# A change to a kernel

A Trainium2 kernel in Tile. Each change is traced through the code before it is run; then its result is given, and at the end why.

## The inputs

From the reference program:

~~~python
D_MODEL = 1024
BATCH = 1
SEQ = 512
DEPTH = 1
W_BRANCH = D_MODEL
N_BRANCH = 3
POOL_WINDOWS = (2, 4, 8, 16)
N_POOL_GROUPS = len(POOL_WINDOWS)
POOL_GROUP = W_BRANCH // N_POOL_GROUPS
SHORT_CONV = 3
CONFORMER_CONV = 31
LN_EPS = 1e-5
ALPHA = (2 * DEPTH) ** 0.25
BETA = (8 * DEPTH) ** -0.25
SPLIT_SIZES = (
    W_BRANCH, W_BRANCH,
    W_BRANCH, W_BRANCH, W_BRANCH, W_BRANCH,
    W_BRANCH, W_BRANCH, W_BRANCH,
    N_BRANCH * D_MODEL,
)
IN_COLS = int(sum(SPLIT_SIZES))
SPLIT_IDX = [int(v) for v in np.cumsum(SPLIT_SIZES)[:-1]]
DEPTH_2 = 2
HEAD_DIM = 64
DIL_PAIRS = ((128, 1), (512, 4), (2048, 16))
N_DIL_GROUPS = len(DIL_PAIRS)
DIL_HEADS_PER_GROUP = 4
DIL_HEADS = N_DIL_GROUPS * DIL_HEADS_PER_GROUP
SB_HEADS = 4
DIL_WIDTH = DIL_HEADS * HEAD_DIM
SB_WIDTH = SB_HEADS * HEAD_DIM
DIL_OUT_WIDTH = DIL_HEADS_PER_GROUP * HEAD_DIM
N_BRANCHES = 2
IN_COLS_2 = 3 * DIL_WIDTH + 3 * SB_WIDTH + N_BRANCHES * D_MODEL
D_FF = 2816
CONV_WIDTH = 3
def setup_inputs(seed=0):
    out = dict(first_inputs(seed))
    for name, value in second_inputs(seed + 1).items():
        if name != "x":
            out[name + "_2"] = value
    return out
def setup_inputs(seed=0):
    import zlib
    import numpy as np
    out = dict(_drawn_inputs(seed))
    spreads = {}
    factors = {'b_ada': 8.0,
     'b_in': 8.0,
     'pool_scale': 8.0,
     'sc_b': 51.368,
     'cf_b': 8.0,
     'cf_ln_g': 33.461,
     'cf_ln_b': 64.0,
     'b_gate_2': 2.682,
     'conv_b_2': 4.078}
    for name, (base, spread) in spreads.items():
        noise = np.random.default_rng([zlib.crc32(name.encode()), seed]).standard_normal(out[name].shape)
        drawn = base * np.exp(spread * noise) if base else spread * noise
        out[name] = __import__('jax').numpy.asarray(drawn.astype(out[name].dtype))
    for name, factor in factors.items():
        out[name] = (out[name] * factor).astype(out[name].dtype)
    return out
~~~

## The kernel

This version passes the check below. Parts that the changes do not touch are left out, as marked.

~~~python
import math
from collections import deque
from contextlib import ExitStack
import concourse.bass as bass
import concourse.tile as tile
from concourse import mybir
from concourse._compat import with_exitstack
F32 = mybir.dt.float32
F32R = mybir.dt.float32r
I32 = mybir.dt.int32
AF = mybir.ActivationFunctionType
ALU = mybir.AluOpType
AX = mybir.AxisListType
P = 128
D = 1024
S = 512
KT = D // P
HD = 64
DFF = 2816
FT = DFF // P
FH = FT // 2
N_CONV = 31
EPS = 1e-5
ALPHA = 2.0 ** 0.25
NEG = -1e30
SCALE = HD ** -0.5
POOL_W = (2, 4, 8, 16)
INV_FREQ = (1.0, 0.1939227432012558, 0.03760603070259094, 0.007292664609849453,
            0.0014142135623842478, 0.00027424818836152554, 5.3182957344688475e-05,
            1.0313385246263351e-05)
NST = 6
TWO_PI = 2.0 * math.pi
# ... lines 33 to 35 left out
MAGIC = 1.5 * 2.0 ** 23
R_MAX = 3.1415925
VEC = {}
# ... lines 39 to 47 left out
NVEC = _n
CST = {}
# ... lines 50 to 57 left out
NCST = _n
class Chunk:
    def __init__(self, src, split=True):
        self.src, self.do_split = src, split
        self.w = src.shape[1]
        self.raw = self.hi = self.lo = None
class Job:
    def __init__(self, run, chunks=(), epi=None, dve=0.0, pe=0.0, mid=None, ahead=2):
        self.run, self.chunks, self.epi, self.dve, self.pe, self.mid = run, chunks, epi, dve, pe, mid
        self.ahead = ahead
@with_exitstack
def hybrid_stack_kernel(ctx: ExitStack, tc: tile.TileContext, a, out):
    nc = tc.nc
    pe, dve, act, pool, sync = nc.tensor, nc.vector, nc.scalar, nc.gpsimd, nc.sync
    const = ctx.enter_context(tc.tile_pool(name="const", bufs=1))
    sl = ctx.enter_context(tc.tile_pool(name="sl", bufs=51))
    pd = ctx.enter_context(tc.tile_pool(name="pd", bufs=12))
    wraw = ctx.enter_context(tc.tile_pool(name="wraw", bufs=4))
    wsp = ctx.enter_context(tc.tile_pool(name="wsp", bufs=6))
    tiny = ctx.enter_context(tc.tile_pool(name="tiny", bufs=2))
    psp = ctx.enter_context(tc.tile_pool(name="psp", bufs=8, space=bass.MemoryType.PSUM))
    def slot(name="s", dt=F32):
        return sl.tile([P, S], dt, tag="s", name=name)
    def pslot(name="p"):
        return pd.tile([P, S + 32], F32, tag="p", name=name)
    def bank(name="ps"):
        return psp.tile([P, S], F32, tag="ps", name=name)
    vec = const.tile([P, NVEC], F32, name="vec")
    cst = const.tile([P, NCST], F32, name="cst")
    ones = const.tile([P, P], F32, name="ones")
    mean = const.tile([P, P], F32, name="mean")
    small = const.tile([P, 4], F32, name="small")
    modc = const.tile([P, 24], F32, name="modc")
    cact = const.tile([P, 8], F32, name="cact")
    cosT = const.tile([P, S], F32, name="cosT")
    sinT = const.tile([P, S], F32, name="sinT")
    plane = const.tile([P, KT, S], F32, name="plane")
    def vcol(name, j=0):
        c = VEC[name] + j
        return vec[:, c:c + 1]
    def cs(name, lo=0, hi=None):
        o, w = CST[name]
        return cst[:, o + lo:o + (w if hi is None else hi)]
    eps_c, one_c, hpi_c = small[:, 0:1], small[:, 1:2], small[:, 2:3]
    ident = cs("ident")
    def split_x(src, scale=None, name="x"):
        hi = slot(name + "h", F32R)
        lo = slot(name + "l", F32R)
        if scale is None:
            act.activation(hi, src, AF.Copy)
            dve.tensor_tensor(lo, src, hi.bitcast(F32), op=ALU.subtract)
        else:
            act.activation(hi, src, AF.Copy, scale=scale)
            dve.scalar_tensor_tensor(lo, src, scale, hi.bitcast(F32), op0=ALU.mult, op1=ALU.subtract)
        return hi, lo
    def rstd_from(ms_ps, name="R"):
        r = slot(name)
        act.activation(r, ms_ps, AF.Sqrt, bias=eps_c)
        dve.reciprocal(r, r)
        return r
    jobs = []
    bg = deque()
    state = {"credit": 0.0}
    def dma_chunk(c):
        c.raw = wraw.tile([P, 1024], F32, tag="raw", name="raw")
        sync.dma_start(c.raw[:, :c.w], c.src)
    def split_chunk(c):
        if not c.do_split:
            return
        c.hi = wsp.tile([P, 1024], F32R, tag="w", name="whi")
        c.lo = wsp.tile([P, 1024], F32R, tag="w", name="wlo")
        act.activation(c.hi[:, :c.w], c.raw[:, :c.w], AF.Copy)
        dve.tensor_tensor(c.lo[:, :c.w], c.raw[:, :c.w], c.hi[:, :c.w].bitcast(F32), op=ALU.subtract)
    def run_bg(flush=False):
        while bg and (flush or state["credit"] > 0):
            if bg[0][0] == "lag":
                if flush or bg[0][1] <= 0:
                    bg.popleft()
                    continue
                break
            cost, fn = bg.popleft()
            fn()
            state["credit"] -= cost
    def run_jobs():
        order, last = [], []
        seen = set()
        for j in jobs:
            for c in j.chunks:
                if id(c) not in seen:
                    seen.add(id(c))
                    order.append(c)
            last.append(len(order))
        nd = ns = 0
        for j, need in zip(jobs, last):
            while nd < min(len(order), need + 3):
                dma_chunk(order[nd])
                nd += 1
            while ns < need:
                split_chunk(order[ns])
                ns += 1
            j.run()
            while ns < min(len(order), need + j.ahead):
                split_chunk(order[ns])
                ns += 1
            if j.mid:
                j.mid()
            state["credit"] = min(state["credit"] + j.pe - j.dve, 4000.0)
            if bg and bg[0][0] == "lag":
                bg[0] = ("lag", bg[0][1] - 1)
            run_bg()
            if j.epi:
                j.epi()
    def gemm(chunks, xs, epi, dve_ns=0.0, mid=None, n_k=None, cols=None, t0=0, t1=S, tag="gm"):
        box = {}
        def run():
            ps = bank(tag)
            box["ps"] = ps
            x = xs()
            seq, low = [], []
            k = 0
            for c in chunks:
                offs = cols if cols is not None else [i * P for i in range(c.w // P)]
                for o in offs:
                    hi, lo = x[k]
                    seq.append((c.hi[:, o:o + P], hi))
                    seq.append((c.hi[:, o:o + P], lo))
                    low.append((c.lo[:, o:o + P], hi))
                    k += 1
            seq += low
            for i, (w, v) in enumerate(seq):
                pe.matmul(ps[:, t0:t1], w, v[:, t0:t1], start=(i == 0), stop=(i == len(seq) - 1))
        n = n_k or sum(c.w // P for c in chunks)
        if cols is not None:
            n = len(cols) * len(chunks)
        new = sum(c.w for c in chunks) * 1.13 if cols is None else 0.0
        j = Job(run, chunks, lambda: epi(box.pop("ps")), dve=dve_ns + new, pe=n * 3 * 216.0, mid=mid)
        jobs.append(j)
        return j
    def group(chunks, per, xs, n_m, epi, before=None, tag="gr"):
        box = {}
        n_k = per * len(chunks)
        def run(ci):
            c = chunks[ci]
            for kk in range(per):
                k = ci * per + kk
                if before:
                    before(k)
                xh, xl = xs(k)
                for m in range(n_m):
                    if k == 0:
                        box[m] = bank(tag)
                    o = (kk * n_m + m) * P
                    pe.matmul(box[m], c.hi[:, o:o + P], xh, start=(k == 0), stop=False)
                    pe.matmul(box[m], c.lo[:, o:o + P], xh, start=False, stop=False)
                    pe.matmul(box[m], c.hi[:, o:o + P], xl, start=False, stop=(k == n_k - 1))
        def end():
            for m in range(n_m):
                epi(box.pop(m), m)
        return [Job(lambda ci=ci: run(ci), (c,), end if ci == len(chunks) - 1 else None,
                    dve=c.w * 1.13, pe=per * n_m * 3 * 216.0) for ci, c in enumerate(chunks)]
    def step(fn, pe_ns=0.0, dve_ns=0.0, chunks=(), ahead=2):
        jobs.append(Job(fn, chunks, None, dve=dve_ns, pe=pe_ns, ahead=ahead))
    def add_bg(cost, fn):
        bg.append((cost, fn))
    T = {}
    def start():
        xn = []
        for i in range(4):
            t = wsp.tile([P, D], F32, tag="w", name="xn")
            sync.dma_start(t, a["x"][i * P:(i + 1) * P, :])
            xn.append(t)
        act.dma_start(cst[:, 0:P], a["cst"][:, 0:P])
        act.dma_start(vec, a["vec"])
        dve.memset(ones, 1.0)
        dve.memset(mean, 1.0 / D)
        dve.memset(eps_c, EPS)
        dve.memset(one_c, 1.0)
        dve.memset(hpi_c, math.pi / 2)
        act.activation(cact, vec[:, VEC["c"]:VEC["c"] + 8], AF.Silu)
        mv = tiny.tile([P, 4, 2], F32, tag="mv", name="mv")
        rs = tiny.tile([P, 4], F32, tag="rs", name="rs")
        nm = tiny.tile([P, 4], F32, tag="nm", name="nm")
        turned = []
        def evacuate():
            for h, (i, ps) in enumerate(turned):
                (act.copy if h else dve.tensor_copy)(
                    plane[:, 4 * h:4 * h + 4, i * P:(i + 1) * P], ps.rearrange("p (k t) -> p k t", k=4))
            turned.clear()
        for i in range(4):
            st = tiny.tile([P, 2, 6], F32, tag="st", name="st")
            for h in range(2):
                dve.bn_stats(st[:, h], xn[i][:, h * S:(h + 1) * S])
            dve.bn_aggr(mv[:, i], st)
            act.activation(rs[:, i:i + 1], mv[:, i, 1:2], AF.Sqrt, bias=eps_c)
            dve.reciprocal(rs[:, i:i + 1], rs[:, i:i + 1])
            dve.scalar_tensor_tensor(nm[:, i:i + 1], mv[:, i, 0:1], -1.0, rs[:, i:i + 1],
                                     op0=ALU.mult, op1=ALU.mult)
            act.activation(xn[i], xn[i], AF.Identity, bias=nm[:, i:i + 1], scale=rs[:, i:i + 1])
            evacuate()
            for h in range(2):
                ps = bank("xtp")
                for q in range(4):
                    k = 4 * h + q
                    pe.transpose(ps[:, q * P:(q + 1) * P], xn[i][:, k * P:(k + 1) * P], ident)
                turned.append((i, ps))
        evacuate()
    def late_loads():
        act.dma_start(cst[:, P:], a["cst"][:, P:])
        posi = sl.tile([P, S], I32, tag="s", name="posi")
        act.dma_start(posi, a["pos"].to_broadcast([P, S]))
        T["posi"] = posi
    def ada_acc(parts, n):
        accs = [tiny.tile([P, 256], F32, tag="acc", name="acc", bufs=4) for _ in parts]
        for kt in range(4):
            for acc, (w, k0) in zip(accs, parts):
                c = cact[:, k0 + kt:k0 + kt + 1]
                if kt == 0:
                    dve.tensor_scalar(acc[:, :n], w[:, kt], c, None, op0=ALU.mult)
                else:
                    dve.scalar_tensor_tensor(acc[:, :n], w[:, kt], c, acc[:, :n], op0=ALU.mult, op1=ALU.add)
        return accs
    def ada_col(accs, ps, o, lo):
        for i, acc in enumerate(accs):
            pe.matmul(ps[:, o:o + 64], acc[:, lo:lo + P], ones[:, 0:64], start=(i == 0), stop=(i == len(accs) - 1))
    def mod_block(k):
        parts = [(c.raw.rearrange("p (k n) -> p k n", k=4), 4 * i) for i, c in enumerate(ada[k])]
        accs = ada_acc(parts, 256)
        ps = bank("mod")
        ada_col(accs, ps, 0, 0)
        ada_col(accs, ps, 64, P)
        dve.tensor_tensor(modc[:, k:k + 1], ps[:, 0:1], vcol("b_ada", k), op=ALU.add)
        dve.scalar_tensor_tensor(modc[:, 8 + k:9 + k], ps[:, 64:65], 1.0, vcol("b_ada", 8 + k),
                                 op0=ALU.add, op1=ALU.add)
        u = plane[:, k]
        act.activation(u, u, AF.Identity, bias=modc[:, k:k + 1], scale=modc[:, 8 + k:9 + k])
        hi, lo = slot("uh", F32R), slot("ul", F32R)
        act.activation(hi, u, AF.Copy)
        pool.tensor_tensor(lo, u, hi.bitcast(F32), op=ALU.subtract)
        T.setdefault("u", {})[k] = (hi, lo)
    ada = [[Chunk(a["w_ada"][k, i], split=False) for i in range(2)] for k in range(KT)]
    ada_g = [Chunk(a["w_ada_g"][k], split=False) for k in range(KT)]
    wst = [Chunk(a["w_start"][k]) for k in range(KT)]
    sps = {}
    def start_k(k, lo, hi):
        c = wst[k]
        xh, xl = T["u"][k]
        for m in range(lo, hi):
            if k == 0:
                sps[m] = bank("st")
            w = slice(m * P, (m + 1) * P)
            pe.matmul(sps[m], c.hi[:, w], xh, start=(k == 0), stop=False)
            pe.matmul(sps[m], c.lo[:, w], xh, start=False, stop=False)
            pe.matmul(sps[m], c.hi[:, w], xl, start=False, stop=(k == KT - 1))
    xs_u = lambda: [T["u"][k] for k in range(KT)]
    def first_gemm(m, epi, dve_ns):
        gemm([Chunk(a["w_in"][m])], xs_u, epi, dve_ns, tag=f"in{m}")
    A_V, A_G, B_B, B_C, B_H, B_G, C_A, C_B, C_G, MRG = (0, 8, 16, 24, 32, 40, 48, 56, 64, 72)
    step(start, ahead=1)
    step(lambda: mod_block(0), chunks=ada[0], ahead=1)
    for k in range(KT):
        step(lambda k=k: start_k(k, 0, 4), chunks=(wst[k],), ahead=1)
        if k + 1 < KT:
            step(lambda k=k: mod_block(k + 1), chunks=ada[k + 1], ahead=1)
        step(lambda k=k: start_k(k, 4, NST), ahead=1)
    step(late_loads)
    sg = {}
    def epi_cb(ps, t):
        sg[t] = slot("sg")
        act.activation(sg[t], ps, AF.Sigmoid, bias=vcol("b_in", C_B + t))
    gp = {}
    def epi_ca(ps, t):
        g = pslot("g")
        gp[t] = g
        dve.memset(g[:, 0:N_CONV - 1], 0.0)
        dve.scalar_tensor_tensor(g[:, N_CONV - 1:N_CONV - 1 + S], ps, vcol("b_in", C_A + t), sg.pop(t),
                                 op0=ALU.add, op1=ALU.mult)
        queue_conv(t)
    hc = {}
    def queue_conv(t):
        def tap(j):
            g = gp[t]
            src = g[:, j:j + S]
            w = vcol("cf_w", j * 8 + t)
            if j == 0:
                hc[t] = slot("hc")
                dve.tensor_scalar(hc[t], src, w, vcol("cf_b", t), op0=ALU.mult, op1=ALU.add)
            else:
                dve.scalar_tensor_tensor(hc[t], src, w, hc[t], op0=ALU.mult, op1=ALU.add)
            if j == N_CONV - 1:
                del gp[t]
# ... lines 348 to 350 left out
    def csum(t):
        if t == 1:
            T["cs"] = slot("cs")
            dve.tensor_tensor(T["cs"], hc[0], hc[1], op=ALU.add)
        elif t > 1:
            dve.tensor_tensor(T["cs"], T["cs"], hc[t], op=ALU.add)
        if t == KT - 1:
            queue_cln()
    def queue_cln():
        bg.append(("lag", 1))
        def mu():
            ps = bank("mu")
            pe.matmul(ps, mean, T.pop("cs"), start=True, stop=True)
            T["cmu"] = slot("cmu")
            act.copy(T["cmu"], ps)
        add_bg(0.0, mu)
        def center(t):
            dve.tensor_tensor(hc[t], hc[t], T["cmu"], op=ALU.subtract)
            q = slot("q")
            act.activation(q, hc[t], AF.Square)
            if t == 0:
                T["cv"] = q
            else:
                dve.tensor_tensor(T["cv"], T["cv"], q, op=ALU.add)
            if t == KT - 1:
                T.pop("cmu")
        for t in range(KT):
            add_bg(1204.0, lambda t=t: center(t))
        bg.append(("lag", 1))
        def rs():
            ps = bank("var")
            pe.matmul(ps, mean, T.pop("cv"), start=True, stop=True)
            T["cr"] = rstd_from(ps, "cr")
        add_bg(3269.0, rs)
        def norm(t):
            dve.tensor_tensor(hc[t], hc[t], T["cr"], op=ALU.mult)
        for t in range(KT):
            add_bg(602.0, lambda t=t: norm(t))
    for m in range(NST):
        step(lambda m=m: epi_cb(sps.pop(m), m))
# ... lines 391 to 394 left out
    def rope1():
# ... lines 396 to 405 left out
        act.activation(cosT, k1, AF.Sin, bias=hpi_c, scale=-1.0)
        dve.tensor_scalar(sinT, sinT, cs("sgn"), None, op0=ALU.mult)
    step(rope1, dve_ns=5000.0)
    gacc = {}
    def gate_acc(j):
        w = ada_g[j].raw.rearrange("p (k n) -> p k n", k=8)
        gacc[j] = ada_acc([(w[:, 0:4], 0), (w[:, 4:8], 4)], P)
    def gate_col(j):
        ps = bank("mod")
        ada_col(gacc.pop(j), ps, 0, 0)
        dve.tensor_tensor(modc[:, 16 + j:17 + j], ps[:, 0:1], vcol("b_ada", 16 + j), op=ALU.add)
    y = {}
    pooled, ag = {}, {}
    def epi_av(ps, t):
# ... lines 420 to 434 left out
        tt = tiny.tile([P, 16], F32, tag="tt", name="tt")
# ... lines 436 to 438 left out
    def epi_ag(ps, t):
        ag[t] = slot("ag")
        act.activation(ag[t], ps, AF.Silu, bias=vcol("b_in", A_G + t))
    def epi_ya(ps, t):
        z = slot("ya")
        dve.scalar_tensor_tensor(z, ps, vcol("pool_scale", t), ag.pop(t), op0=ALU.mult, op1=ALU.mult)
        y[t] = split_x(z, name="y")
    pw = [Chunk(a["pool_w"][i]) for i in range(2)]
    def pool_jobs(g):
        for mt in range(2):
            t = 2 * g + mt
            o = ((g % 2) * 2 + mt) * 256
            gemm([pw[g // 2]], lambda g=g: [pooled[2 * g], pooled[2 * g + 1]],
                 lambda ps, t=t: epi_ya(ps, t), 1300.0, cols=[o, o + P], tag="pool")
# ... lines 453 to 471 left out
    def epi_mrg(ps, b, t):
        gm[b, t] = slot("gm")
        act.activation(gm[b, t], ps, AF.Sigmoid, bias=vcol("b_in", MRG + 8 * b + t))
    def epi_br(ps, b, t):
        if b == 0:
            macc[t] = slot("macc")
            dve.tensor_tensor(macc[t], ps, gm.pop((b, t)), op=ALU.mult)
            return
        g = gm.pop((b, t))
        dve.tensor_tensor(g, ps, g, op=ALU.mult)
        dve.tensor_tensor(macc[t], macc[t], g, op=ALU.add)
        if b == 2:
            mx[t] = split_x(macc.pop(t), name="m")
    xs_y = lambda: [y[k] for k in range(KT)]
    def mrg(b, t):
        first_gemm(MRG + 8 * b + t, lambda ps: epi_mrg(ps, b, t), 0.0)
    def br(b, t):
        gemm([Chunk(a["w_branch"][b * 8 + t])], xs_y, lambda ps: epi_br(ps, b, t), 1300.0, tag=f"br{b}")
# ... lines 490 to 495 left out
    def epi_bc(ps, t):
        bt["c", t] = slot("bc")
        act.activation(bt["c", t], ps, AF.Identity, bias=vcol("b_in", B_C + t))
# ... lines 499 to 508 left out
    def epi_bb(ps, t):
        z = bt["z", t]
        dve.scalar_tensor_tensor(z, ps, vcol("b_in", B_B + t), z, op0=ALU.add, op1=ALU.mult)
    def epi_bg(ps, t):
        g = slot("bg")
        act.activation(g, ps, AF.Silu, bias=vcol("b_in", B_G + t))
        z = bt.pop(("z", t))
        dve.tensor_tensor(z, z, g, op=ALU.mult)
        y[t] = split_x(z, name="y")
# ... lines 518 to 528 left out
    cg = {}
    def epi_cg(ps, t):
        cg[t] = slot("cg")
        act.activation(cg[t], ps, AF.Silu, bias=vcol("b_in", C_G + t))
    for t in range(KT):
        first_gemm(C_G + t, lambda ps, t=t: epi_cg(ps, t), 0.0)
    def y_c(t):
        h = hc.pop(t)
        act.activation(h, h, AF.Silu, bias=vcol("cf_ln_b", t), scale=vcol("cf_ln_g", t))
        g = cg.pop(t)
        dve.tensor_tensor(g, h, g, op=ALU.mult)
        y[t] = split_x(g, name="y")
    def y_c_all():
        run_bg(flush=True)
        for t in range(KT):
            y_c(t)
    mrg(2, 0)
    jobs[-1].mid = y_c_all
    for t in range(1, KT):
        mrg(2, t)
    for t in range(KT):
        br(2, t)
    x = {t: plane[:, t] for t in range(KT)}
    hx = {}
    rms = {}
    def warm_sqrt():
        act.activation(small[:, 3:4], eps_c, AF.Sqrt)
    def accumulate(box, key, v):
        if key not in box:
            box[key] = v
        elif (key, "n") not in box:
            s = slot(key)
            dve.tensor_tensor(s, box[key], v, op=ALU.add)
            box[key], box[key, "n"] = s, True
        else:
            dve.tensor_tensor(box[key], box[key], v, op=ALU.add)
    def take(box, key):
        box.pop((key, "n"), None)
        return box.pop(key)
    def load_x():
        for t in range(KT):
            pool.dma_start(x[t], a["xT"][t])
    def d_sums(t):
        accumulate(T, "d1", x[t])
        q = slot("q")
        act.activation(q, x[t], AF.Square)
        accumulate(T, "d2", q)
    def pilot():
        ps = bank("pilot")
        pe.matmul(ps, mean, take(T, "zs"), start=True, stop=True)
        T["c"] = slot("c")
        act.activation(T["c"], ps, AF.Copy, scale=4.0)
# ... lines 581 to 603 left out
    def rms_add(t, lo=0, hi=S):
        q = slot("q")
        act.activation(q[:, lo:hi], x[t][:, lo:hi], AF.Square)
        accumulate(rms, "acc", q) if hi - lo == S else accumulate_part(lo, hi, q)
    def accumulate_part(lo, hi, q):
        if ("acc", lo) not in rms:
            rms["acc", lo] = q
        else:
            s = rms["acc", lo]
            dve.tensor_tensor(s[:, lo:hi], s[:, lo:hi], q[:, lo:hi], op=ALU.add)
    def rms_done():
        ps = bank("ms")
        pe.matmul(ps, mean, take(rms, "acc"), start=True, stop=True)
        rms["R"] = rstd_from(ps)
    def new_h(t, gain):
        hx[t] = split_x(x[t], scale=gain, name="h")
# ... lines 620 to 632 left out
        act.activation(m2, m2, AF.Sqrt, bias=eps_c)
        T["r"] = slot("r")
        dve.reciprocal(T["r"], m2)
    def ln_tile(t):
        dve.tensor_tensor(x[t], x[t], T["mu"], op=ALU.subtract)
        dve.tensor_tensor(x[t], x[t], T["r"], op=ALU.mult)
        act.activation(x[t], x[t], AF.Identity, bias=vcol("ln_b", t), scale=vcol("ln_g", t))
        new_h(t, vcol("norm_mix", t))
        rms_add(t)
    step(ln_stats)
    xs_h = lambda: [hx[k] for k in range(KT)]
    SWAP = [(i + 8) % 16 if i < 16 else i for i in range(32)]
    def mix_layer(l):
        qk, V, L = {}, {}, {}
        W = a["w_qk"]
        def tables():
            rms_done()
            L["R"] = rms.pop("R")
            L["C"], L["S"] = slot("C"), slot("S")
            dve.tensor_tensor(L["C"], cosT, L["R"], op=ALU.mult)
            dve.tensor_tensor(L["S"], sinT, L["R"], op=ALU.mult)
        def rcols():
            ps = bank("rc")
            r = L["R"]
            for i in range(4):
                pe.transpose(ps[:, i * 32:(i + 1) * 32], r[0:32, i * P:(i + 1) * P], ident[0:32, 0:32])
                pe.transpose(ps[:, P + i * 32:P + (i + 1) * 32], r[0:32, i::4], ident[0:32, 0:32])
            rc = tiny.tile([P, 8], F32, tag="rcol", name="rcol")
            dve.tensor_copy(rc, ps[:, 0:256:32])
            L["rc"] = rc
        def epi_rope(ps, name):
            q0 = slot("q0")
            act.copy(q0, ps)
            q1 = slot("q1")
            dve.stream_shuffle(q1, q0, SWAP)
            dve.tensor_tensor(q1, q1, L["S"], op=ALU.mult)
            dve.tensor_tensor(q0, ps, L["C"], op=ALU.mult)
            dve.tensor_tensor(q0, q0, q1, op=ALU.add)
            qk[name] = q0
        def epi_s(ps, name):
            z = slot("sq")
            if name[0] == "sq":
                dve.scalar_tensor_tensor(z, ps, SCALE, L["R"], op0=ALU.mult, op1=ALU.mult)
            else:
                dve.tensor_tensor(z, ps, L["R"], op=ALU.mult)
            qk[name] = z
        base = {"dq": 0, "dk": 6, "sq": 12, "sk": 14}
        idx = {}
        def qk_job(nm, mid=None):
            m = base[nm[0]] + nm[1]
            rope = nm[0][0] == "d"
            gemm([Chunk(W[l * 16 + m])], xs_h,
                 (lambda ps: epi_rope(ps, nm)) if rope else (lambda ps: epi_s(ps, nm)),
                 2500.0 if rope else 660.0, mid=mid, tag="qk")
            idx[nm] = len(jobs) - 1
        pair0 = [(v, m) for m in (0, 2, 4) for v in ("dq", "dk")]
        if l == 0:
            jobs.extend(group([Chunk(a["w_qk0"][k]) for k in range(KT)], 1, lambda k: hx[k], 6,
                              lambda ps, m: epi_rope(ps, pair0[m]), before=ln_tile, tag="qk0"))
            jobs[-1].mid = tables
            idx["dk", 4] = len(jobs) - 1
            qk_job(("sq", 0), rcols)
        else:
            for n, nm in enumerate(pair0):
                qk_job(nm, tables if n == 0 else (rcols if n == 3 else None))
            qk_job(("sq", 0))
        qk_job(("sk", 0))
        vps = {}
        def v_run(s, ci, c):
            for i in range(4):
                if ci == 0:
                    vps[s, i] = bank("v")
                for kk in range(2):
                    k = 2 * ci + kk
                    hi, lo = hx[k]
                    tk = slice(i * P, (i + 1) * P) if s == 0 else slice(i, S, 4)
                    o = slice(kk * S, (kk + 1) * S)
                    pe.matmul(vps[s, i], hi[:, tk], c.hi[:, o], start=(k == 0), stop=False)
                    pe.matmul(vps[s, i], hi[:, tk], c.lo[:, o], start=False, stop=False)
                    pe.matmul(vps[s, i], lo[:, tk], c.hi[:, o], start=False, stop=(k == KT - 1))
        def v_epi(s):
            for i in range(4):
                V[s, i] = slot("V")
                act.activation(V[s, i], vps.pop((s, i)), AF.Copy, scale=L["rc"][:, 4 * s + i:4 * s + i + 1])
        for s in range(2):
            for ci in range(4):
                c = Chunk(a["w_v"][(l * 2 + s) * 4 + ci])
                jobs.append(Job(lambda s=s, ci=ci, c=c: v_run(s, ci, c), (c,),
                                (lambda s=s: v_epi(s)) if ci == 3 else None, dve=1130.0, pe=5184.0))
            idx["V", s] = len(jobs) - 1
        for nm in [(v, m) for m in (1, 3, 5) for v in ("dq", "dk")] + [("sq", 1), ("sk", 1)]:
            qk_job(nm)
        gate = {}
        def epi_gate(ps, m):
            gate[m] = slot("ga")
            dve.tensor_tensor(gate[m], ps, L["R"], op=ALU.mult)
        for m in range(16):
            gemm([Chunk(a["w_gate"][l * 16 + m])], xs_h, lambda ps, m=m: epi_gate(ps, m), 660.0, tag="gate")
        end = len(jobs)
        st, Pm, PT, AT, acc, oT, sT = {}, {}, {}, {}, {}, {}, {}
        def stats(pr):
            if pr not in st:
                st[pr] = tiny.tile([P, 2, 2, 2, 4], F32, tag="own", name="own")
            return st[pr]
        def d_score(h, side, b):
# ... lines 738 to 742 left out
            mxt = tiny.tile([P, 2], F32, tag="mxt", name="mxt", bufs=4)
# ... lines 744 to 767 left out
            nb = tiny.tile([P, 2], F32, tag="nb", name="nb", bufs=4)
# ... lines 769 to 776 left out
        def d_exchange(pr):
            own = stats(pr)
            oth = tiny.tile([P, 2, 2, 2, 4], F32, tag="oth", name="oth")
            ps = bank("ex")
            tmp = tiny.tile([P, 2, 4, 4, 4], F32, tag="tmp", name="tmp")
# ... lines 782 to 786 left out
            red = tiny.tile([P, 2, 4, 4], F32, tag="red", name="red")
# ... lines 788 to 794 left out
            w = tiny.tile([P, 5, 2, 2, 4], F32, tag="wx", name="wx")
# ... lines 796 to 804 left out
            f = tiny.tile([P, 2, 2, 4], F32, tag="f", name="f")
            dve.tensor_tensor(f, w[:, 1], w[:, 3], op=ALU.mult)
            st[pr, "f"] = f
        def d_turn(h, side, b):
            f = st[h // 2, "f"]
            s = Pm[h, side, b]
            for ii in range(2):
                i = 2 * b + ii
                lo = ii * 256 + (P if (side == 0 and i == 0) else 0)
                hi = ii * 256 + 256
                dve.tensor_scalar(s[:, lo:hi], s[:, lo:hi], f[:, side, h % 2, i:i + 1], None, op0=ALU.mult)
# ... lines 816 to 886 left out
        PLACE = {0: (0, 0), 1: (1, 0), 3: (1, 3 * P), 2: (2, 0)}
# ... lines 888 to 914 left out
        place = {}
        def put(j, fn):
            place.setdefault(j, []).append(fn)
# ... lines 918 to 927 left out
        def put_stick(h, j):
            put(j, lambda: [s_score(h, i) for i in (0, 1)])
            put(j + 1, lambda: s_score(h, 2))
            put(j + 2, lambda: s_score(h, 3))
            put(j + 4, lambda: s_trans(h))
            put(max(j + 6, idx["V", 0] + 1), lambda: s_pv(h))
# ... lines 934 to 938 left out
        for j, fns in place.items():
            job = jobs[j]
            old = job.mid
            def mid(fns=fns, old=old):
                if old:
                    old()
                for f in fns:
                    f()
            job.mid = mid
            job.pe += 1500.0 * len(fns)
        def sig_gates():
            for m in [v for t in range(8) for v in (t, 8 + t)]:
                act.activation(gate[m], gate[m], AF.Sigmoid, bias=vcol("b_gate", l * 16 + m))
        step(sig_gates)
        mixed = {}
        def proj(t, pa, pb):
            box = {}
            def run():
                hx.clear()
                for nm, c, src in (("a", pa, oT), ("b", pb, sT)):
                    ps = bank("pj")
                    box[nm] = ps
                    o = (t % 4) * 256
                    seq = []
                    for k in range(2):
                        w = slice(o + k * P, o + (k + 1) * P)
                        hi, lo = src[k]
                        seq += [(c.hi[:, w], hi), (c.hi[:, w], lo), (c.lo[:, w], hi)]
                    for i, (wt, v) in enumerate(seq):
                        pe.matmul(ps, wt, v, start=(i == 0), stop=(i == 5))
            def epi():
                ga, gb = gate.pop(t), gate.pop(8 + t)
                dve.tensor_tensor(ga, box.pop("a"), ga, op=ALU.mult)
                dve.tensor_tensor(gb, box.pop("b"), gb, op=ALU.mult)
                dve.tensor_tensor(ga, ga, gb, op=ALU.add)
                mixed[t] = split_x(ga, name="mi")
            jobs.append(Job(run, (pa, pb), epi, dve=2500.0, pe=2600.0))
        def epi_wo(ps, t):
            dve.tensor_tensor(x[t], ps, x[t], op=ALU.add)
            new_h(t, vcol("norm_ffn", l * 8 + t))
            rms_add(t)
        grp = group([Chunk(a["w_out2g"][l * 4 + i]) for i in range(4)], 2, lambda k: mixed[k], 4, epi_wo, tag="wog")
        def wo(t):
            gemm([Chunk(a["w_out2"][l * 8 + t])], lambda: [mixed[k] for k in range(KT)],
                 lambda ps: epi_wo(ps, t), 2000.0, tag="wo2")
        for half in range(2):
            pa, pb = Chunk(a["w_pa"][l * 2 + half]), Chunk(a["w_pb"][l * 2 + half])
            for t in range(4 * half, 4 * half + 4):
                proj(t, pa, pb)
                if t in (3, 5, 7):
                    jobs.append(grp[(t - 3) // 2])
        wo(4)
        jobs.append(grp[3])
        for t in (5, 6, 7):
            wo(t)
    def ffn_layer(l):
        f, L = {}, {}
        ca = {}
        def ready():
            rms_done()
            L["R"] = rms.pop("R")
# ... lines 1000 to 1002 left out
            dve.tensor_tensor(b[:, 2:2 + S], ps, L["R"], op=ALU.mult)
# ... lines 1004 to 1010 left out
            dve.tensor_tensor(z, z, L["R"], op=ALU.mult)
            ca[t] = z
        def epi_b(ps, t):
            z = ca.pop(t)
            dve.tensor_tensor(z, ps, z, op=ALU.mult)
            f[t] = split_x(z, name="f")
        def up(t):
            gemm([Chunk(a["w_up"][l * 44 + t])], xs_h, lambda ps: epi_a(ps, t), 2700.0,
                 mid=ready if t == 0 else None, tag="upa")
            gemm([Chunk(a["w_up"][l * 44 + FT + t])], xs_h, lambda ps: epi_b(ps, t), 1300.0, tag="upb")
        def down(part, lo=0, hi=S):
            last = l == 1 and part == 1
            def epi(ps, t):
                v = x[t][:, lo:hi]
                dve.tensor_tensor(v, ps[:, lo:hi], v, op=ALU.add)
                if part == 1:
                    if l == 0:
                        new_h(t, vcol("norm_mix", 8 + t))
                    rms_add(t, lo, hi)
                    if last:
                        act.activation(v, v, AF.Copy, scale=vcol("norm_final", t))
                        if t == KT - 1:
                            warm_sqrt()
            for t in range(KT):
                o = part * FH * P
                cks = [Chunk(a["w_down"][l * 8 + t][:, o:o + 768]),
                       Chunk(a["w_down"][l * 8 + t][:, o + 768:o + FH * P])]
                gemm(cks, lambda: [f[part * FH + k] for k in range(FH)], lambda ps, t=t: epi(ps, t),
                     2000.0 if part else 660.0, tag=f"down{part}", t0=lo, t1=hi)
                if part == 1 and t == 0 and lo == 0:
                    jobs[-1].mid = hx.clear
                if last and t == 0 and lo > 0:
                    jobs[-1].mid = lambda: finish(0, lo)
        for t in range(FH + 2):
            up(t)
        down(0)
        def drop():
            for k in range(FH):
                f.pop(k)
        step(drop)
        for t in range(FH + 2, FT):
            up(t)
        if l == 0:
            down(1)
        else:
            down(1, 0, S // 2)
            down(1, S // 2, S)
    def finish(lo, hi):
        ps = bank("ms")
        pe.matmul(ps[:, lo:hi], mean, rms.pop(("acc", lo))[:, lo:hi], start=True, stop=True)
        r = slot("R")
        act.activation(r[:, lo:hi], ps[:, lo:hi], AF.Sqrt, bias=eps_c)
        dve.reciprocal(r[:, lo:hi], r[:, lo:hi])
        for t in range(KT):
            v = x[t][:, lo:hi]
            (pool if t in (1, 4) else dve).tensor_tensor(v, v, r[:, lo:hi], op=ALU.mult)
            (sync if t % 2 else act).dma_start(out[t][:, lo:hi], v)
    for l in range(2):
        mix_layer(l)
        ffn_layer(l)
    step(lambda: finish(S // 2, S))
    with tc.manual_schedule():
        run_jobs()
def _consts():
    import numpy as np
    c = np.zeros((P, NCST), np.float32)
    def put(name, v):
        o, w = CST[name]
        c[:, o:o + w] = np.asarray(v, np.float32).reshape(P, w)
    i = np.arange(P)
    t, s = i[:, None], i[None, :]
    put("ident", np.eye(P))
    put("m0", np.concatenate([np.where(s >= t, 0.0, NEG), np.where(s <= t, 0.0, NEG)], 1))
    put("m12", np.concatenate([np.where(s <= t, 0.0, NEG),
                               np.where((s <= t) & ((t - s) % 4 == 0), 0.0, NEG)], 1))
    put("keep", np.where(s < t, 1.0, 0.0))
    put("drop", np.where(s < t, 0.0, NEG))
    sel, selp = np.zeros((P, 4, P)), np.zeros((P, 4, P))
    for u in range(P):
        for r in range(4):
            sel[4 * (u % 32) + r, r, u] = 1.0
    for q in range(P):
        for j in range(4):
            selp[32 * j + q // 4, j, q] = 1.0
    put("sel", sel)
    put("selp", selp)
    put("bm", (i[:, None] // 32 == np.arange(4)[None]) * 1.0)
    put("bmp", (i[:, None] % 4 == np.arange(4)[None]) * 1.0)
    lane = i % HD
    put("freq", np.where(lane < 16, np.array(INV_FREQ, np.float32)[lane % 8], 0.0))
    put("sgn", np.where(lane < 8, -1.0, np.where(lane < 16, 1.0, 0.0)))
    put("rc", np.tile(1.0 / np.arange(1, 17, dtype=np.float64), (P, 1)))
    return c
def _tiles(w):
    k, m = w.shape
    return w.reshape(k // P, P, m // P, P).transpose(2, 1, 0, 3).reshape(m // P, P, k)
def kernel(**inputs):
# ... lines 1108 to 1112 left out
    def cols(v):
        return v.reshape(-1, P).T
    vec = cat([cols(g[n]) for n in (
        "c", "b_ada", "b_in", "pool_scale", "sc_w", "sc_b", "cf_w", "cf_b", "cf_ln_g", "cf_ln_b",
        "ln_g", "ln_b", "norm_mix_2", "b_gate_2", "norm_ffn_2", "conv_w_2", "conv_b_2", "norm_final_2")], 1)
# ... lines 1118 to 1120 left out
    def chunks4(w):
        return w.reshape(2, P, 2, 4, P).transpose(2, 1, 3, 0, 4).reshape(2, P, 1024)
    def chunks_v(w):
        return w.reshape(4, 2, P, S).transpose(0, 2, 1, 3).reshape(4, P, 1024)
    pw = g["pool_w"][0].reshape(2, 2, 2, P, 2, P).transpose(0, 3, 1, 4, 2, 5).reshape(2, P, 1024)
    arrays = {
        "x": x,
        "xT": x.T.reshape(KT, P, S),
        "pos": g["positions_2"].reshape(1, S),
        "vec": vec,
        "cst": _consts(),
        "w_ada": g["w_ada"][0][:, :2 * D].reshape(2, 4, P, 2, KT, P).transpose(4, 0, 2, 1, 3, 5).reshape(KT, 2, P, 1024),
        "w_ada_g": _tiles(g["w_ada"][0][:, 2 * D:]),
        "w_start": c_b.reshape(KT, P, NST * P),
        "w_in": _tiles(w_in),
        "pool_w": pw,
# ... lines 1137 to 1143 left out
        "w_gate": cat([_tiles(w2[l][:, 3072:5120]) for l in range(2)]),
# ... lines 1145 to 1152 left out
    a = {n: nc.dram_tensor(f"in_{n}", v.shape, mybir.dt.from_np(v.dtype), kind="ExternalInput").ap()
         for n, v in arrays.items()}
    out = nc.dram_tensor("out_0", (KT, P, S), F32, kind="ExternalOutput").ap()
# ... lines 1156 to 1161 left out
~~~

## The check

Each version is built for the chip and then run in the instruction-level simulator with its race detector on. The run must end, and the outputs must be finite and agree with the reference within bounds. A version can fail by a data race, a semaphore race, a deadlock, NaN or inf, wrong values, a read of memory that it has not written, or a refusal by the build. The simulator fills memory that was never written with NaN and refuses most reads of bytes that still belong to an earlier tile. Tile gives a tile its slot at its first write; tiles of one tag take their slots in the order in which the code first writes them, while other ready work may be reordered; a deadlock over slots is found when the kernel is built.

## Change 1, to the kernel above

~~~diff
--- before.py
+++ after.py
@@ -64,16 +64,16 @@
 class Job:
     def __init__(self, run, chunks=(), epi=None, dve=0.0, pe=0.0, mid=None, ahead=2):
         self.run, self.chunks, self.epi, self.dve, self.pe, self.mid = run, chunks, epi, dve, pe, mid
-        self.ahead = ahead
+        self.ahead, self.loads = ahead, 3
 @with_exitstack
 def hybrid_stack_kernel(ctx: ExitStack, tc: tile.TileContext, a, out):
     nc = tc.nc
     pe, dve, act, pool, sync = nc.tensor, nc.vector, nc.scalar, nc.gpsimd, nc.sync
     const = ctx.enter_context(tc.tile_pool(name="const", bufs=1))
-    sl = ctx.enter_context(tc.tile_pool(name="sl", bufs=51))
+    sl = ctx.enter_context(tc.tile_pool(name="sl", bufs=47))
     pd = ctx.enter_context(tc.tile_pool(name="pd", bufs=12))
     wraw = ctx.enter_context(tc.tile_pool(name="wraw", bufs=4))
-    wsp = ctx.enter_context(tc.tile_pool(name="wsp", bufs=6))
+    wsp = ctx.enter_context(tc.tile_pool(name="wsp", bufs=8))
     tiny = ctx.enter_context(tc.tile_pool(name="tiny", bufs=2))
     psp = ctx.enter_context(tc.tile_pool(name="psp", bufs=8, space=bass.MemoryType.PSUM))
     def slot(name="s", dt=F32):
@@ -119,7 +119,7 @@
     bg = deque()
     state = {"credit": 0.0}
     def dma_chunk(c):
-        c.raw = wraw.tile([P, 1024], F32, tag="raw", name="raw")
+        c.raw = slot("raw") if c.w <= S else wraw.tile([P, 1024], F32, tag="raw", name="raw")
         sync.dma_start(c.raw[:, :c.w], c.src)
     def split_chunk(c):
         if not c.do_split:
@@ -138,27 +138,36 @@
             cost, fn = bg.popleft()
             fn()
             state["credit"] -= cost
-    def run_jobs():
-        order, last = [], []
+    def run_jobs(ahead_dma=3):
+        loads, splits, n_load, n_split = [], [], [], []
         seen = set()
         for j in jobs:
             for c in j.chunks:
                 if id(c) not in seen:
                     seen.add(id(c))
-                    order.append(c)
-            last.append(len(order))
+                    loads.append(c)
+                    c.place = len(loads)
+                    if c.do_split:
+                        splits.append(c)
+            n_load.append(len(loads))
+            n_split.append(len(splits))
         nd = ns = 0
-        for j, need in zip(jobs, last):
-            while nd < min(len(order), need + 3):
-                dma_chunk(order[nd])
+        def load_to(n):
+            nonlocal nd
+            while nd < min(len(loads), n):
+                dma_chunk(loads[nd])
                 nd += 1
-            while ns < need:
-                split_chunk(order[ns])
+        def split_to(n):
+            nonlocal ns
+            while ns < min(len(splits), n):
+                load_to(splits[ns].place)
+                split_chunk(splits[ns])
                 ns += 1
+        for j, need, need_s in zip(jobs, n_load, n_split):
+            load_to(need + j.loads)
+            split_to(need_s)
             j.run()
-            while ns < min(len(order), need + j.ahead):
-                split_chunk(order[ns])
-                ns += 1
+            split_to(need_s + j.ahead)
             if j.mid:
                 j.mid()
             state["credit"] = min(state["credit"] + j.pe - j.dve, 4000.0)
@@ -220,14 +229,17 @@
     def add_bg(cost, fn):
         bg.append((cost, fn))
     T = {}
-    def start():
-        xn = []
+    def first_loads():
+        T["xn"] = []
         for i in range(4):
             t = wsp.tile([P, D], F32, tag="w", name="xn")
             sync.dma_start(t, a["x"][i * P:(i + 1) * P, :])
-            xn.append(t)
-        act.dma_start(cst[:, 0:P], a["cst"][:, 0:P])
-        act.dma_start(vec, a["vec"])
+            T["xn"].append(t)
+            if i == 0:
+                act.dma_start(cst[:, 0:P], a["cst"][:, 0:P])
+                act.dma_start(vec, a["vec"])
+    def start():
+        xn = T.pop("xn")
         dve.memset(ones, 1.0)
         dve.memset(mean, 1.0 / D)
         dve.memset(eps_c, EPS)
@@ -268,19 +280,20 @@
         T["posi"] = posi
     def ada_acc(parts, n):
         accs = [tiny.tile([P, 256], F32, tag="acc", name="acc", bufs=4) for _ in parts]
-        for kt in range(4):
-            for acc, (w, k0) in zip(accs, parts):
-                c = cact[:, k0 + kt:k0 + kt + 1]
-                if kt == 0:
-                    dve.tensor_scalar(acc[:, :n], w[:, kt], c, None, op0=ALU.mult)
+        runs = [[(w[:, i], k0 + i) for w, k0 in p for i in range(w.shape[1])] for p in parts]
+        for n_th, row in enumerate(zip(*runs)):
+            for acc, (w, kt) in zip(accs, row):
+                c = cact[:, kt:kt + 1]
+                if n_th == 0:
+                    dve.tensor_scalar(acc[:, :n], w, c, None, op0=ALU.mult)
                 else:
-                    dve.scalar_tensor_tensor(acc[:, :n], w[:, kt], c, acc[:, :n], op0=ALU.mult, op1=ALU.add)
+                    dve.scalar_tensor_tensor(acc[:, :n], w, c, acc[:, :n], op0=ALU.mult, op1=ALU.add)
         return accs
     def ada_col(accs, ps, o, lo):
         for i, acc in enumerate(accs):
             pe.matmul(ps[:, o:o + 64], acc[:, lo:lo + P], ones[:, 0:64], start=(i == 0), stop=(i == len(accs) - 1))
     def mod_block(k):
-        parts = [(c.raw.rearrange("p (k n) -> p k n", k=4), 4 * i) for i, c in enumerate(ada[k])]
+        parts = [[(c.raw.rearrange("p (k n) -> p k n", k=2), 2 * i) for i, c in enumerate(ada[k])][h::2] for h in (0, 1)]
         accs = ada_acc(parts, 256)
         ps = bank("mod")
         ada_col(accs, ps, 0, 0)
@@ -294,7 +307,7 @@
         act.activation(hi, u, AF.Copy)
         pool.tensor_tensor(lo, u, hi.bitcast(F32), op=ALU.subtract)
         T.setdefault("u", {})[k] = (hi, lo)
-    ada = [[Chunk(a["w_ada"][k, i], split=False) for i in range(2)] for k in range(KT)]
+    ada = [[Chunk(a["w_ada"][k, i], split=False) for i in range(4)] for k in range(KT)]
     ada_g = [Chunk(a["w_ada_g"][k], split=False) for k in range(KT)]
     wst = [Chunk(a["w_start"][k]) for k in range(KT)]
     sps = {}
@@ -312,13 +325,17 @@
     def first_gemm(m, epi, dve_ns):
         gemm([Chunk(a["w_in"][m])], xs_u, epi, dve_ns, tag=f"in{m}")
     A_V, A_G, B_B, B_C, B_H, B_G, C_A, C_B, C_G, MRG = (0, 8, 16, 24, 32, 40, 48, 56, 64, 72)
-    step(start, ahead=1)
-    step(lambda: mod_block(0), chunks=ada[0], ahead=1)
+    step(start, ahead=0)
+    jobs[-1].loads = 13
+    step(lambda: mod_block(0), chunks=ada[0], ahead=0)
+    jobs[-1].loads = 13
     for k in range(KT):
-        step(lambda k=k: start_k(k, 0, 4), chunks=(wst[k],), ahead=1)
+        step(lambda k=k: start_k(k, 0, 2), chunks=(wst[k],), ahead=0)
+        jobs[-1].loads = 13
         if k + 1 < KT:
             step(lambda k=k: mod_block(k + 1), chunks=ada[k + 1], ahead=1)
-        step(lambda k=k: start_k(k, 4, NST), ahead=1)
+            jobs[-1].loads = 13
+        step(lambda k=k: start_k(k, 2, NST), ahead=1)
     step(late_loads)
     sg = {}
     def epi_cb(ps, t):
@@ -357,7 +374,7 @@
         if t == KT - 1:
             queue_cln()
     def queue_cln():
-        bg.append(("lag", 1))
+        bg.append(("lag", 3))
         def mu():
             ps = bank("mu")
             pe.matmul(ps, mean, T.pop("cs"), start=True, stop=True)
@@ -376,7 +393,7 @@
                 T.pop("cmu")
         for t in range(KT):
             add_bg(1204.0, lambda t=t: center(t))
-        bg.append(("lag", 1))
+        bg.append(("lag", 3))
         def rs():
             ps = bank("var")
             pe.matmul(ps, mean, T.pop("cv"), start=True, stop=True)
@@ -409,7 +426,7 @@
     gacc = {}
     def gate_acc(j):
         w = ada_g[j].raw.rearrange("p (k n) -> p k n", k=8)
-        gacc[j] = ada_acc([(w[:, 0:4], 0), (w[:, 4:8], 4)], P)
+        gacc[j] = ada_acc([[(w[:, 0:4], 0)], [(w[:, 4:8], 4)]], P)
     def gate_col(j):
         ps = bank("mod")
         ada_col(gacc.pop(j), ps, 0, 0)
@@ -531,19 +548,16 @@
         cg[t] = slot("cg")
         act.activation(cg[t], ps, AF.Silu, bias=vcol("b_in", C_G + t))
     for t in range(KT):
-        first_gemm(C_G + t, lambda ps, t=t: epi_cg(ps, t), 0.0)
+        first_gemm(C_G + t, lambda ps, t=t: (epi_cg(ps, t), y_c(t)), 1300.0)
+        if t == 0:
+            jobs[-1].mid = lambda: run_bg(flush=True)
     def y_c(t):
         h = hc.pop(t)
         act.activation(h, h, AF.Silu, bias=vcol("cf_ln_b", t), scale=vcol("cf_ln_g", t))
         g = cg.pop(t)
         dve.tensor_tensor(g, h, g, op=ALU.mult)
         y[t] = split_x(g, name="y")
-    def y_c_all():
-        run_bg(flush=True)
-        for t in range(KT):
-            y_c(t)
     mrg(2, 0)
-    jobs[-1].mid = y_c_all
     for t in range(1, KT):
         mrg(2, t)
     for t in range(KT):
@@ -633,10 +647,15 @@
         act.activation(m2, m2, AF.Sqrt, bias=eps_c)
         T["r"] = slot("r")
         dve.reciprocal(T["r"], m2)
-    def ln_tile(t):
+    def ln_apply(t):
         dve.tensor_tensor(x[t], x[t], T["mu"], op=ALU.subtract)
         dve.tensor_tensor(x[t], x[t], T["r"], op=ALU.mult)
         act.activation(x[t], x[t], AF.Identity, bias=vcol("ln_b", t), scale=vcol("ln_g", t))
+    def ln_tile(t):
+        if t == 0:
+            ln_apply(0)
+        if t + 1 < KT:
+            ln_apply(t + 1)
         new_h(t, vcol("norm_mix", t))
         rms_add(t)
     step(ln_stats)
@@ -697,6 +716,15 @@
                 qk_job(nm, tables if n == 0 else (rcols if n == 3 else None))
             qk_job(("sq", 0))
         qk_job(("sk", 0))
+        gate = {}
+        def epi_gate(ps, m):
+            gate[m] = slot("ga")
+            dve.tensor_tensor(gate[m], ps, L["R"], op=ALU.mult)
+        def gate_job(m):
+            gemm([Chunk(a["w_gate"][l * 16 + m])], xs_h, lambda ps: epi_gate(ps, m), 660.0, tag="gate")
+        early = 2 if l == 0 else 0
+        for m in range(early):
+            gate_job(m)
         vps = {}
         def v_run(s, ci, c):
             for i in range(4):
@@ -722,12 +750,8 @@
             idx["V", s] = len(jobs) - 1
         for nm in [(v, m) for m in (1, 3, 5) for v in ("dq", "dk")] + [("sq", 1), ("sk", 1)]:
             qk_job(nm)
-        gate = {}
-        def epi_gate(ps, m):
-            gate[m] = slot("ga")
-            dve.tensor_tensor(gate[m], ps, L["R"], op=ALU.mult)
-        for m in range(16):
-            gemm([Chunk(a["w_gate"][l * 16 + m])], xs_h, lambda ps, m=m: epi_gate(ps, m), 660.0, tag="gate")
+        for m in range(early, 16):
+            gate_job(m)
         end = len(jobs)
         st, Pm, PT, AT, acc, oT, sT = {}, {}, {}, {}, {}, {}, {}
         def stats(pr):
@@ -946,15 +970,17 @@
                     f()
             job.mid = mid
             job.pe += 1500.0 * len(fns)
-        def sig_gates():
-            for m in [v for t in range(8) for v in (t, 8 + t)]:
+        def sig_gates(t):
+            for m in (t, 8 + t):
                 act.activation(gate[m], gate[m], AF.Sigmoid, bias=vcol("b_gate", l * 16 + m))
-        step(sig_gates)
         mixed = {}
         def proj(t, pa, pb):
             box = {}
             def run():
                 hx.clear()
+                for n in ((0, 1) if t == 0 else (t + 1,)):
+                    if n < KT:
+                        sig_gates(n)
                 for nm, c, src in (("a", pa, oT), ("b", pb, sT)):
                     ps = bank("pj")
                     box[nm] = ps
@@ -985,8 +1011,8 @@
             pa, pb = Chunk(a["w_pa"][l * 2 + half]), Chunk(a["w_pb"][l * 2 + half])
             for t in range(4 * half, 4 * half + 4):
                 proj(t, pa, pb)
-                if t in (3, 5, 7):
-                    jobs.append(grp[(t - 3) // 2])
+                if t in (2, 4, 6):
+                    jobs.append(grp[(t - 2) // 2])
         wo(4)
         jobs.append(grp[3])
         for t in (5, 6, 7):
@@ -1039,8 +1065,8 @@
                      2000.0 if part else 660.0, tag=f"down{part}", t0=lo, t1=hi)
                 if part == 1 and t == 0 and lo == 0:
                     jobs[-1].mid = hx.clear
-                if last and t == 0 and lo > 0:
-                    jobs[-1].mid = lambda: finish(0, lo)
+                if last and lo > 0:
+                    jobs[-1].mid = (lambda t=t: finish_tile(t - 1, 0, lo, dve)) if t else (lambda: finish_stats(0, lo))
         for t in range(FH + 2):
             up(t)
         down(0)
@@ -1055,21 +1081,30 @@
         else:
             down(1, 0, S // 2)
             down(1, S // 2, S)
-    def finish(lo, hi):
+    def finish_stats(lo, hi):
         ps = bank("ms")
         pe.matmul(ps[:, lo:hi], mean, rms.pop(("acc", lo))[:, lo:hi], start=True, stop=True)
         r = slot("R")
         act.activation(r[:, lo:hi], ps[:, lo:hi], AF.Sqrt, bias=eps_c)
         dve.reciprocal(r[:, lo:hi], r[:, lo:hi])
+        rms["R", lo] = r
+    def finish_tile(t, lo, hi, eng):
+        v = x[t][:, lo:hi]
+        eng.tensor_tensor(v, v, rms["R", lo][:, lo:hi], op=ALU.mult)
+        (sync if t % 2 else act).dma_start(out[t][:, lo:hi], v)
+    def finish():
+        lo, hi = S // 2, S
+        finish_stats(lo, hi)
         for t in range(KT):
-            v = x[t][:, lo:hi]
-            (pool if t in (1, 4) else dve).tensor_tensor(v, v, r[:, lo:hi], op=ALU.mult)
-            (sync if t % 2 else act).dma_start(out[t][:, lo:hi], v)
+            finish_tile(t, lo, hi, pool if t in (1, 4) else dve)
+            if t == 0:
+                finish_tile(KT - 1, 0, lo, pool)
     for l in range(2):
         mix_layer(l)
         ffn_layer(l)
-    step(lambda: finish(S // 2, S))
+    step(finish)
     with tc.manual_schedule():
+        first_loads()
         run_jobs()
 def _consts():
     import numpy as np
@@ -1129,7 +1164,7 @@
         "pos": g["positions_2"].reshape(1, S),
         "vec": vec,
         "cst": _consts(),
-        "w_ada": g["w_ada"][0][:, :2 * D].reshape(2, 4, P, 2, KT, P).transpose(4, 0, 2, 1, 3, 5).reshape(KT, 2, P, 1024),
+        "w_ada": g["w_ada"][0][:, :2 * D].reshape(4, 2, P, 2, KT, P).transpose(4, 0, 2, 1, 3, 5).reshape(KT, 4, P, S),
         "w_ada_g": _tiles(g["w_ada"][0][:, 2 * D:]),
         "w_start": c_b.reshape(KT, P, NST * P),
         "w_in": _tiles(w_in),
~~~

### Trace

1. Hunks in order.
 - `Job` gains `loads = 3`. `sl` goes 51→47, `wsp` 6→8.
 - `dma_chunk` puts chunks with `c.w <= S` into tag "s".
 - `run_jobs` counts loads and splits separately.
 - `first_loads` is taken out of `start`.
 - `ada_acc`, `mod_block`, `gate_acc` and the `w_ada` layout change: four chunks of 512 columns per k instead of two of 1024.
 - The opening steps get `loads = 13` and new m ranges 0–2 and 2–6.
 - Both lags become 3.
 - `y_c` moves into the C_G epilogues.
 - `ln_tile` applies one tile ahead.
 - Two gate gemms of layer 0 move before V.
 - `sig_gates` is split per t. `grp` jobs move one proj earlier.
 - `finish` splits into stats and tiles.

2. Space. One "s" slot is 512·4 = 2048 B per partition and one "w" slot is 4096 B. The change is −4·2048 + 2·4096 = 0 bytes, so the total is unchanged.

3. `w_ada` values. The old layout gave chunk i the k-tiles 4i..4i+3. `reshape(4, 2, P, 2, KT, P)` with the same transpose gives [KT,4,P,2,2,P], so chunk i holds k-tiles 2i and 2i+1, each 256 wide (shift, scale). `k=2, 2 * i` matches. `[h::2]` gives chunks 0,2 (k-tiles 0,1,4,5) and chunks 1,3 (k-tiles 2,3,6,7). Each of the eight is used once, and `ada_col` adds the two accumulators. `gate_acc` gives one part per list, k-tiles 0–3 and 4–7. Values agree up to rounding order.

4. Load-ahead in the opening. Positions: ada0 1–4, wst0 5, ada1 6–9, wst1 10, ..., ada7 36–39, wst7 40, later chunks from 41.
 - `start` loads to 13 and `mod_block(0)` to 17.
 - `start_k(0,0,2)` loads to 18 and splits wst0.
 - `mod_block(1)` (need 9) loads to 22, then splits wst1. "w" holds 4 xn + 2 + 2 = 8.
 - Middle trip: `mod_block(3)` (need 19) loads to 32, including wst5. Its raw slot was wst1's, split earlier in code.
 - Last: `start_k(7,0,2)` needs 40 and asks for 53, thirteen later chunks into four `raw` slots.

5. Can those late DMAs deadlock? The sync queue would hold DMA 43 until wst6 is split, 44 until wst7 is split, then 45 until 41 is split. Every ada DMA sits at 39 or below, ahead of them, so no "s" tile is queued behind a blocked `raw`. wst6 and wst7 need only "w" slots, freed by earlier `start_k` matmuls. The blocked DMAs wait only on splits of earlier loads. The unchanged code already asked for five raws (need 2 + 3) before `mod_block(0)` read any of four, so a load waiting on a release written later is a pattern this builder accepts. If unsplit `ada_g` chunks lie among the later loads, their placement is in omitted lines. Split-ahead now skips them, so several in a row could hold all four slots; the printed lines do not decide that.

6. "s" slots in the opening: u reaches 16, ada loads run about 17 ahead, few others. Below 47.

7. `first_loads` writes xn, `cst[:, 0:P]` and `vec` before `run_jobs`. `start` pops `T["xn"]`, and the Silu on `vec` follows the load. Every read has a writer under the same name.

8. PSUM in the opening: six "st" banks plus one "mod" at a time is at most 7 of 8. With m 0–2 first, `mod_block(1)` takes its bank before st2..st5, and its short life ends in DVE reads. The bound holds.

9. `y_c` at C_G. In job t=0, `mid` flushes `bg` before `epi`, so every `hc[t]` is normalised before `y_c(0)`. Lags are popped by flush, and `queue_cln` entries appended during the loop are drained by it. `y[t]` is overwritten while only mrg and br(2) remain in the printed order. br(1) is in omitted lines before C_G.

10. Slots here. After C_G: u 16 + y 16 + macc 8 = 40. `mrg(2,0..6)` adds 7 gm, 47 in all. `gm[2,7]` would be the 48th, but it is written from the bank of `mrg(2,7)`, whose matmuls are the last readers of u, so 16 slots are free by then. If one more tile lived here, `gm[2,6]` would wait on the `mrg(2,7)` matmuls, whose weights were already split ahead. Exactly 47 therefore does not close a cycle.

11. `ln_tile`: t=0 applies tiles 0 and 1, t=3 applies 4, t=7 applies none. Each tile is applied once, before its `new_h`.

12. Attention in layer 0. Before the V jobs the live tiles are hx 16, qk 8, R/C/S 3 and gates 2: 29. V brings 37. Eight more qk would give 45 plus rope temporaries, less whatever finished pairs release. d_score, d_trans, put_pair and s_pv are omitted in part or whole, so the peak with 47 slots cannot be formed. `idx` is recorded by `len(jobs) - 1`, so the two earlier gates shift `idx["V", s]` consistently. The calls that set the placements, and their check against `end`, are omitted.

13. `sig_gates`: proj(0) does 0 and 1, proj(3) does 4, proj(6) does 7, proj(7) none. `epi` of proj(t) pops gates already passed through Sigmoid exactly once.

14. `grp` order: grp[0] follows proj(2) and needs mixed 0,1; grp[1] follows proj(4), needs 2,3; grp[2] follows proj(6), needs 4,5; grp[3] follows wo(4), needs 6,7. All exist. "w" slots: pa0, pb0, grp0, pa1 fill 8 after proj(0). pb1 is split after the grp0 run, whose two slots are released by matmuls already issued. Even if it had to wait for pa0, proj(3)'s matmuls need two banks; grp holds four, proj(2)'s two are drained by DVE work already queued ahead. No cycle. With six slots this order would have been tighter, so 8 fits the move.

15. FFN slots: during up(12), f 24 + hx 16 + R + z + hi/lo is about 44, plus temporaries of the partly omitted `epi_a`. It fits within 47 as far as printed.

16. `finish`: in the second-half down, t=0 writes `rms["R", 0]` from ("acc", 0), complete after the first pass. t=1..7 finish tiles 0..6, and `finish` does tile 7 on pool plus all second halves. That is sixteen output stores, each once. The epilogues touch columns 256–511 while `finish_tile` touches 0–255. `rms["R", lo]` does not collide with `rms["R"]`. GpSimd operands are all SBUF, which suits the Trainium skill's PSUM page: GpSimd cannot access PSUM.

17. Weighing. No printed line yields wrong data or an unwritten read. The riskiest new access is the run of `raw` loads up to 53; it is closed by step 5, since each waits only on splits of earlier loads. The remaining risk is a slot deadlock from 47 "s" slots in the omitted attention lines, or from skipped `ada_g` chunks. The forecast is a pass.

Verdict before the run: it passes the check (chance of passing: 74 in 100).

### Result

The version deadlocked.

~~~text
DeadlockException: Deadlock detected!
Tile raw_3815 (needed by I-3816, InstDMACopy from kernel.py::123) is waiting for a slot of tag 'raw' (without tag= or offset=, a tile's tag is its name) of pool 'wraw' (bufs=4); all of that tag's slots are held by raw_3639, raw_3696, raw_3741, raw_3783.
Tile q_3678 (needed by I-3679, InstActivation from kernel.py::387) is waiting for a slot of tag 's' of pool 'sl' (bufs=47); all of that tag's slots are held by cmu_3672, cv_3603, hc_1021, hc_1884, hc_2226, hc_2457, hc_2725, hc_3008, hc_3323, hc_797, macc_2078, macc_2154, macc_2231, macc_2307, macc_2383, macc_2461, macc_2537, macc_2574, q_3675, uh_239, uh_283, uh_341, uh_395, uh_449, uh_503, uh_557, uh_611, ul_240, ul_284, ul_342, ul_396, ul_450, ul_504, ul_558, ul_612, yh_2732, yh_2890, yh_3050, yh_3209, yh_3368, yh_3527, yl_2733, yl_2891, yl_3051, yl_3210, yl_3369, yl_3528.
If the tiles on a line above must be live at the same time, raise bufs= for their tag or give some of them another tag.
  line 1191, in kernel: with tile.TileContext(nc) as tc:
~~~

## Trying a fix

`q_3678` is the temporary of `center(1)`. The 47 holders are 16 `uh`/`ul`, 8 `macc`, 8 `hc`, 12 `yh`/`yl`, `cmu_3672`, `cv_3603` (likely branch B's convolution) and `q_3675`, the variance sum. All have readers later in code that cannot run before the write of `q_3678`, so none can be released first; `raw_3815` waits behind the stalled splits. Change 1 set this off with `bufs=47`; step 10 counted only after C_G. Even without temporaries, u, macc, hc and eight y pairs need 48. Returning `wsp` to 6 would pay for 51, but `pa1` would then wait for `grp[0]`, whose `mixed` tiles queue behind that split. `queue_cln` runs after every `gp` tile's last tap, so the centred hc tiles can take eight of the twelve `pd` slots.

~~~diff
--- before.py
+++ after.py
@@ -383,5 +383,7 @@
         add_bg(0.0, mu)
         def center(t):
-            dve.tensor_tensor(hc[t], hc[t], T["cmu"], op=ALU.subtract)
+            h = pslot("hc")[:, :S]
+            dve.tensor_tensor(h, hc[t], T["cmu"], op=ALU.subtract)
+            hc[t] = h
             q = slot("q")
             act.activation(q, hc[t], AF.Square)
~~~

Each `center(t)` now releases an "s" slot before asking for `q`. After two centers the lasting tiles number 45, and with all eight centred and y complete, u, macc and y take 40. No space is added. In `pd` four slots stay for branch B's padded tiles, likely enough. The main remaining risk is the omitted attention code, which the first run never reached with 47 slots. A pass is somewhat more likely than not. Chance of passing: 63 in 100.

The patched version passed the check.

The pass confirms that the patch cures the fault for the check and that 47 "s" slots also suffice in the attention layers; it was not run on a chip. No part of the change is undone, though eight `pd` slots are lent to centred tiles, and a first write in `pd`, of a centred tile or of a padded tile of branch B, may now wait for a slot there. That `cv_3603` has a later reader, and that `csum(7)` follows every last tap, rests on left-out lines. Refilling `wsp` to 6 was not tested.

## Why change 1 failed

The check's own rule decides: tiles of one tag are first written in code order, so a tile whose slot is missing also holds back the later writes of that tag on which a release may depend. Before the change, 51 slots left three above the standing 48, as many as `cmu`, the variance sum and one temporary take; that the remaining temporaries also found slots is shown by that version's pass alone, since branch B's lines are partly left out.

On a chip. The build stops while the instructions are being ordered, so no program exists and nothing reaches a chip.

The trace in hindsight. Step 10 went wrong in its scope, not in its sum. It counted "After C_G: u 16 + y 16 + macc 8 = 40", a moment when `y_c` has already popped every `hc`, and took 47 to be enough without totalling the earlier interval, in which `hc`, written from tap 0 on, is still waiting for `y_c(t)` while `epi_bg` fills `y`.

Step 9 did follow `hc` through the flush, but for values only, not for slots. Step 2 checked bytes, which says nothing about how many tiles must live together. Step 17 did name the 47 slots as a risk, but put it in the attention lines, where the patched version shows that 47 suffice.

To carry over. When a change lowers `bufs` of a shared tag, total the live tiles at each phase where long-lived sets overlap, background-queue tiles included, and not only after one of those sets has been consumed.
